# A change to a kernel

A Trainium2 kernel in Tile. Each change is traced through the code before it is run; then its result is given, and at the end why.

## The inputs

From the reference program:

~~~python
D_MODEL = 1024
BATCH = 1
SEQ = 256
DEPTH = 2
MIX_WIDTH = D_MODEL
GM_HEADS = 4
GM_WIDTH = MIX_WIDTH // 2
GM_HEAD_DIM = GM_WIDTH // GM_HEADS
GM_CHUNK = 128
GLA_HEADS = 4
GLA_WIDTH = MIX_WIDTH - GM_WIDTH
GLA_DV = GLA_WIDTH // GLA_HEADS
GLA_KEY_WIDTH = GLA_WIDTH // 2
GLA_DK = GLA_KEY_WIDTH // GLA_HEADS
GLA_GATE_RANK = 16
GLA_TAU = 16.0
GLA_CHUNK = 64
IN_COLS = 2 * GM_WIDTH + 2 * GLA_KEY_WIDTH + 2 * GLA_WIDTH + GLA_GATE_RANK
D_FF = 2816
N_EXPERTS = 8
TOP_K = 2
D_FF_EXPERT = 3584
N_DENSE = (DEPTH + 1) // 2
N_MOE = DEPTH // 2
LN_EPS = 1e-5
RMS_EPS = 1e-6
DEEPNORM_ALPHA = (2 * DEPTH) ** 0.25
DEEPNORM_BETA = (8 * DEPTH) ** -0.25
kernel_name = 'hybrid_gmlp_gla_deepnorm_moe'
_drawn_inputs = setup_inputs
def setup_inputs(seed: int = 0) -> dict:
    key = jax.random.key(seed)
    ks = jax.random.split(key, 22)
    nrm = jax.random.normal
    f32 = jnp.float32
    D = D_MODEL
    return {
        'x': nrm(ks[0], (BATCH, SEQ, D), f32),
        'w_in': nrm(ks[1], (DEPTH, D, IN_COLS), f32) * D ** -0.5,
        'gm_ws': nrm(ks[2], (DEPTH, GM_HEADS, GM_CHUNK, GM_CHUNK), f32) * GM_CHUNK ** -0.5,
        'gm_bs': 1.0 + 0.1 * nrm(ks[3], (DEPTH, GM_HEADS, GM_CHUNK), f32),
        'gm_ln_g': 1.0 + 0.1 * nrm(ks[4], (DEPTH, GM_WIDTH), f32),
        'gm_ln_b': 0.02 * nrm(ks[5], (DEPTH, GM_WIDTH), f32),
        'gla_wa2': nrm(ks[6], (DEPTH, GLA_GATE_RANK, GLA_KEY_WIDTH), f32) * GLA_GATE_RANK ** -0.5,
        'gla_ba': 0.1 * nrm(ks[7], (DEPTH, GLA_KEY_WIDTH), f32),
        'gla_norm_g': 1.0 + 0.1 * nrm(ks[8], (DEPTH, GLA_WIDTH), f32),
        'w_out': nrm(ks[9], (DEPTH, MIX_WIDTH, D), f32) * MIX_WIDTH ** -0.5 * DEEPNORM_BETA,
        'ln_mix_g': 1.0 + 0.1 * nrm(ks[10], (DEPTH, D), f32),
        'ln_mix_b': 0.02 * nrm(ks[11], (DEPTH, D), f32),
        'ffn_w_gate': nrm(ks[12], (N_DENSE, D, D_FF), f32) * D ** -0.5,
        'ffn_w_up': nrm(ks[13], (N_DENSE, D, D_FF), f32) * D ** -0.5,
        'ffn_w_down': nrm(ks[14], (N_DENSE, D_FF, D), f32) * D_FF ** -0.5 * DEEPNORM_BETA,
        'router_w': nrm(ks[15], (N_MOE, D, N_EXPERTS), f32) * D ** -0.5,
        'exp_w_gate': nrm(ks[16], (N_MOE, N_EXPERTS, D, D_FF_EXPERT), f32) * D ** -0.5,
        'exp_w_up': nrm(ks[17], (N_MOE, N_EXPERTS, D, D_FF_EXPERT), f32) * D ** -0.5,
        'exp_w_down': nrm(ks[18], (N_MOE, N_EXPERTS, D_FF_EXPERT, D), f32) * D_FF_EXPERT ** -0.5 * DEEPNORM_BETA,
        'ln_ffn_g': 1.0 + 0.1 * nrm(ks[19], (DEPTH, D), f32),
        'ln_ffn_b': 0.02 * nrm(ks[20], (DEPTH, D), f32),
    }
def setup_inputs(seed=0):
    import zlib
    import numpy as np
    out = dict(_drawn_inputs(seed))
    spreads = {}
    factors = {'gm_ln_b': 8.0, 'gla_ba': 5.099}
    for name, (base, spread) in spreads.items():
        noise = np.random.default_rng([zlib.crc32(name.encode()), seed]).standard_normal(out[name].shape)
        drawn = base * np.exp(spread * noise) if base else spread * noise
        out[name] = __import__('jax').numpy.asarray(drawn.astype(out[name].dtype))
    for name, factor in factors.items():
        out[name] = (out[name] * factor).astype(out[name].dtype)
    return out
~~~

## The kernel

This version passes the check below.

~~~python
from contextlib import ExitStack
import concourse.bass as bass
import concourse.tile as tile
from concourse import mybir
from concourse.masks import make_identity
from concourse._compat import with_exitstack
F32 = mybir.dt.float32
F32R = mybir.dt.float32r
I32 = mybir.dt.int32
AF = mybir.ActivationFunctionType
ALU = mybir.AluOpType
AX = mybir.AxisListType
P = 128
D = 1024
KT = D // P
DEPTH = 2
H = 4
FF = 2816
FE = 3584
NE = 8
ALPHA = float((2 * DEPTH) ** 0.25)
LN_EPS = 1e-5
RMS_EPS = 1e-6
TAU = 16.0
NS = 16
NX = 2
NR = 6
NC = 3
NQ = 5
NB2 = 10
NB1 = 7
NBT = 15
LEAD = 18
LEAD_E = 8
@with_exitstack
def trunk(ctx: ExitStack, tc: tile.TileContext, x, w_in, gm_ws, gm_bs, gm_ln_g, gm_ln_b, gla_wa2, gla_ba,
          gla_norm_g, w_out, ln_mix_g, ln_mix_b, ffn_g, ffn_u, ffn_d, router_w, exp_g, exp_u, exp_d,
          ln_ffn_g, ln_ffn_b, out):
    nc = tc.nc
    x = x[0]
    out = out[0]
    const = ctx.enter_context(tc.tile_pool(name="const", bufs=1))
    wt = ctx.enter_context(tc.tile_pool(name="wt", bufs=1))
    act = ctx.enter_context(tc.tile_pool(name="act", bufs=2))
    mix_only = ctx.enter_context(ExitStack())
    mix = mix_only.enter_context(tc.tile_pool(name="mix", bufs=1))
    ps_y = ctx.enter_context(tc.tile_pool(name="psy", bufs=4, space=bass.MemoryType.PSUM))
    ps_w = ctx.enter_context(tc.tile_pool(name="psw", bufs=4, space=bass.MemoryType.PSUM))
    def f4(name, dt=F32, shape=(P, D)):
        return act.tile(list(shape), dt, tag="f4", name=name, bufs=2)
    def s2(name, dt=F32, shape=(P, 512)):
        return act.tile(list(shape), dt, tag="s2", name=name, bufs=NB2)
    def s1(name, dt=F32, shape=(P, 256)):
        return mix.tile(list(shape), dt, tag="s1", name=name, bufs=NB1)
    def tiny(name, n, dt=F32):
        return act.tile([P, n], dt, tag="tiny", name=name, bufs=NBT, padded_shape=[P, 32])
    def psy(name, shape=(P, 512), dt=F32):
        return ps_y.tile(list(shape), dt, tag="y", name=name)
    def psw(name, shape=(P, 512), dt=F32):
        return ps_w.tile(list(shape), dt, tag="w", name=name)
    ctx.enter_context(tc.manual_schedule())
    xf = [f4(f"xin{tb}") for tb in range(2)]
    nc.sync.dma_start(xf[0], x[0:P, :])
    warm = const.tile([P, 1], F32, name="warm")
    nc.vector.memset(warm, 0.0)
    nc.scalar.activation(warm, warm, AF.Gelu)
    ident = const.tile([P, P], F32, name="ident")
    make_identity(nc, ident)
    tri = s2("tri")[:, 0:P]
    nc.gpsimd.memset(tri, 1.0 / TAU)
    nc.gpsimd.affine_select(tri, tri, pattern=[[1, P]], compare_op=ALU.is_ge, fill=0.0, base=0,
                            channel_multiplier=-1)
    nc.gpsimd.memset(tri[0:64, 64:128], 0.0)
    suf = s2("suf")[:, 0:P]
    nc.gpsimd.memset(suf, 1.0 / TAU)
    nc.gpsimd.affine_select(suf, suf, pattern=[[-1, P]], compare_op=ALU.is_ge, fill=0.0, base=-1,
                            channel_multiplier=1)
    nc.gpsimd.memset(suf[64:128, 0:64], 0.0)
    cmask = const.tile([P, 2], F32, name="cmask")
    nc.gpsimd.memset(cmask, 0.0)
    nc.gpsimd.memset(cmask[0:64, 0:1], 1.0)
    nc.gpsimd.memset(cmask[64:128, 1:2], 1.0)
    tri_r = mix.tile([P, P], F32R, name="tri_r")
    nc.vector.tensor_copy(tri_r, tri)
    suf_r = mix.tile([P, P], F32R, name="suf_r")
    nc.vector.tensor_copy(suf_r, suf)
    cind_r = const.tile([P, 2], F32R, name="cind_r")
    nc.vector.tensor_scalar(cind_r, cmask, 1.0 / TAU, None, op0=ALU.mult)
    mask_i = tri_r.bitcast(I32)
    mhalf = const.tile([P, 4], F32, name="mhalf")
    nc.gpsimd.memset(mhalf, -0.5)
    qbd = []
    scT = []
    for tb in range(2):
        t = mix.tile([P, 2, 2, P], F32, name=f"qbd{tb}")
        nc.gpsimd.memset(t, 0.0)
        qbd.append(t)
        t = mix.tile([P, H, P], F32, name=f"scT{tb}")
        nc.gpsimd.memset(t, 0.0)
        scT.append(t)
    idle = list(range(NS))
    room = [wt] * NS
    class Stream:
        def __init__(self):
            self.plan, self.index, self.parts, self.raw, self.held = [], {}, {}, {}, {}
            self.loaded = self.split = self.freed = 0
            self.hold = False
            self.now = self.at = 0
            self.lead, self.reserve = LEAD, NR
        def add(self, key, src, a, b, pieces=1, ticks=4):
            self.index[key] = len(self.plan)
            self.plan.append((src, a, b, pieces, self.at))
            self.at += ticks
        def cols(self, key, w, c0, n, pieces=(1, 1), ticks=None):
            v = w[:, c0:c0 + n].rearrange("(k p) n -> p k n", p=P)
            kk = 2048 // n
            for u in range(KT // kk):
                self.add((*key, u), v[:, u * kk:u * kk + kk, :], kk, n, pieces[u], ticks or kk)
        def rows(self, key, w, r0, ticks=4):
            self.add(key, w[r0:r0 + 256, :].rearrange("(k p) n -> p k n", p=P), 2, D, 1, ticks)
        def slot(self, name, dt, a, b):
            n = idle.pop(0)
            t = room[n].tile([P, 2048], dt, tag=f"w{n}", name=name)
            return t[:, 0:a * b].rearrange("p (a b) -> p a b", a=a), n
        def load(self):
            i = self.loaded
            src, a, b, pieces, _ = self.plan[i]
            self.raw[i] = r, _ = self.slot(f"r{i}", F32, a, b)
            n = a // pieces
            for q in range(0, a, n):
                nc.sync.dma_start(r[:, q:q + n, :], src[:, q:q + n, :])
            self.loaded += 1
        def convert(self):
            for _ in self.converting():
                pass
        def converting(self):
            i = self.split
            src, a, b, pieces, _ = self.plan[i]
            if i == self.loaded:
                self.load()
            r, slot = self.raw.pop(i)
            h, sh = self.slot(f"h{i}", F32R, a, b)
            l, sl = self.slot(f"l{i}", F32R, a, b)
            n = a // pieces
            for q in range(0, a, n):
                split(h[:, q:q + n, :], l[:, q:q + n, :], r[:, q:q + n, :])
                yield
            idle.append(slot)
            self.parts[i] = h, l
            self.held[i] = sh, sl
            self.split += 1
        def pump(self, most=100, lead=None):
            lead = lead or self.lead
            while True:
                while self.loaded < len(self.plan) and (
                        len(idle) > 1 + max(0, self.freed + self.reserve - self.split)):
                    self.load()
                if not most or self.split == len(self.plan) or len(idle) < 2:
                    break
                if self.plan[self.split][4] > self.now + lead:
                    break
                self.convert()
                most -= 1
        def get(self, key):
            i = self.index[key]
            while self.split <= i:
                self.convert()
            return self.parts[i]
        def free(self, key):
            assert self.index[key] == self.freed, (key, self.index[key], self.freed)
            self.parts.pop(self.freed)
            idle.extend(self.held.pop(self.freed))
            self.freed += 1
    W = Stream()
    class Task:
        def __init__(self, gen):
            self.gen, self.wait, self.over = gen, 0, False
            side.append(self)
            self.step()
        def step(self):
            try:
                self.wait = next(self.gen)
            except StopIteration:
                self.over = True
        def finish(self):
            while not self.over:
                self.step()
    side = []
    def tick(n=1):
        for _ in range(n):
            for t in list(side):
                if not t.over:
                    t.wait -= 1
                    if t.wait <= 0:
                        t.step()
            side[:] = [t for t in side if not t.over]
            W.now += 1
            W.pump(0 if W.hold else 100)
    def mm3(ps, xh, xl, wh, wl, start, stop):
        nc.tensor.matmul(ps, xh, wh, start=start, stop=False)
        nc.tensor.matmul(ps, xh, wl, start=False, stop=False)
        nc.tensor.matmul(ps, xl, wh, start=False, stop=stop)
    def split(dst_h, dst_l, src):
        nc.scalar.activation(dst_h, src, AF.Copy)
        nc.vector.tensor_tensor(dst_l, src, dst_h.bitcast(F32), op=ALU.subtract)
    def bcast(v, n):
        return v.rearrange("(o n) -> o n", o=1).broadcast_to([P, n])
    def load_gb(g, b, nm):
        r = []
        for v, n in ((g, "g"), (b, "b")):
            r.append([])
            for hf in range(2):
                t = s2(f"{n}{nm}{hf}")
                nc.gpsimd.dma_start(t, bcast(v[hf * 512:hf * 512 + 512], 512))
                r[-1].append(t)
        return r
    def rsqrt(dst, src, eps, n):
        nc.vector.tensor_scalar(dst, src, eps, None, op0=ALU.add)
        nc.gpsimd.tensor_tensor(dst, dst, mhalf[:, 0:n], op=ALU.pow)
    def norm(y, st, gt, bt, nm):
        mv = tiny(f"mv{nm}", 2)
        nc.vector.bn_aggr(mv, st)
        rs = tiny(f"rs{nm}", 1)
        rsqrt(rs, mv[:, 1:2], LN_EPS, 1)
        for hf in range(2):
            s = slice(hf * 512, hf * 512 + 512)
            nc.vector.scalar_tensor_tensor(y[:, s], y[:, s], mv[:, 0:1], gt[hf], op0=ALU.subtract, op1=ALU.mult)
            nc.vector.scalar_tensor_tensor(y[:, s], y[:, s], rs, bt[hf], op0=ALU.mult, op1=ALU.add)
    def to_T(tb, nm, xT):
        xh = act.tile([P, KT, P], F32R, tag="xh", name=f"xh{nm}{tb}")
        xl = act.tile([P, KT, P], F32R, tag="xl", name=f"xl{nm}{tb}")
        xT[tb] = xh, xl
        for hf in range(2):
            tp = psw(f"tp{nm}{tb}{hf}", (P, 4, P))
            for j in range(4):
                c = (hf * 4 + j) * P
                nc.tensor.transpose(tp[:, j, :], xf[tb][:, c:c + P], ident)
            split(xh[:, hf * 4:hf * 4 + 4, :], xl[:, hf * 4:hf * 4 + 4, :], tp)
            if hf == 0:
                yield 2
    def ln_T(py, tb, gb, nm, xT, lag, release):
        W.hold = True
        st = tiny(f"st{nm}{tb}", 12)
        for hf in range(2):
            s = slice(hf * 512, hf * 512 + 512)
            nc.vector.scalar_tensor_tensor(xf[tb][:, s], xf[tb][:, s], ALPHA, py[tb][hf], op0=ALU.mult, op1=ALU.add)
            nc.vector.bn_stats(st[:, hf * 6:hf * 6 + 6], xf[tb][:, s])
        norm(xf[tb], st, *gb, f"{nm}{tb}")
        if tb == 1:
            W.pump(1, 100)
        yield lag
        yield from to_T(tb, nm, xT)
        if release:
            W.hold = False
            W.pump()
    def boundary(mm, py, gb, nm, xT, release=True):
        W.lead = 100
        mm(0)
        W.lead = LEAD
        t0 = Task(ln_T(py, 0, gb, nm, xT, 8, False))
        mm(1)
        t0.finish()
        return Task(ln_T(py, 1, gb, nm, xT, 10, release))
    def products(keys, xT, n, nm, done, ready=None, paired=False):
        if paired:
            for i, key in enumerate(keys):
                ps = [psw(f"{nm}{i}{tb}") for tb in range(2)]
                for u in range(2):
                    wh, wl = W.get((*key, u))
                    for tb in range(2):
                        xh, xl = xT[tb]
                        for j in range(4):
                            k = 4 * u + j
                            mm3(ps[tb], xh[:, k, :], xl[:, k, :], wh[:, j, :], wl[:, j, :], k == 0, k == KT - 1)
                            tick()
                        if u == 1:
                            done(i, tb, ps[tb])
                    W.free((*key, u))
            return
        for tb in range(2):
            if tb == 1 and ready is not None:
                ready.finish()
            for i, key in enumerate(keys):
                p = psw(f"{nm}{i}{tb}")
                kk = 2048 // n
                for u in range(KT // kk):
                    wh, wl = W.get((*key, u))
                    xh, xl = xT[tb]
                    for j in range(kk):
                        k = u * kk + j
                        mm3(p[:, 0:n], xh[:, k, :], xl[:, k, :], wh[:, j, :], wl[:, j, :], k == 0, k == KT - 1)
                        tick()
                    if tb == 1:
                        W.free((*key, u))
                done(i, tb, p)
    def transposed_parts(sg, nm, kt):
        tp = psw(f"th{nm}", (P, 4, P))
        for j in range(kt):
            nc.tensor.transpose(tp[:, j, :], sg[:, j * P:(j + 1) * P], ident)
        ch = act.tile([P, 4, P], F32R, tag="ch", name=f"ch{nm}", bufs=4)
        cl = act.tile([P, 4, P], F32R, tag="cl", name=f"cl{nm}", bufs=4)
        split(ch[:, 0:kt, :], cl[:, 0:kt, :], tp[:, 0:kt, :])
        return ch, cl
    def row_mm(py, key, ck, cl, first, last):
        wh, wl = W.get(key)
        for j in range(2):
            for hf in range(2):
                s = slice(hf * 512, hf * 512 + 512)
                mm3(py[hf], ck[:, j, :], cl[:, j, :], wh[:, j, s], wl[:, j, s], first and j == 0, last and j == 1)
            tick(2)
    wa_h, wa_l, wa2 = [], [], []
    stage = const.tile([P, P], F32, name="stage")
    nc.gpsimd.memset(stage, 0.0)
    cols = const.tile([P, H * DEPTH], F32, name="cols")
    def column_vectors():
        stp = psy("stp", (P, P))
        nc.tensor.transpose(stp, stage, ident)
        nc.vector.tensor_copy(cols, stp[:, 0:H * DEPTH])
    def bs_col(l, h):
        return cols[:, H * l + h:H * l + h + 1]
    def small_weights(l, queue, lag):
        t = s2(f"wa{l}", F32, (P, KT, 16))
        queue.dma_start(t, w_in[l, :, 2560:2576].rearrange("(k p) n -> p k n", p=P))
        t2 = mix.tile([17, 256], F32, tag="wa2", name=f"wa2_{l}")
        queue.dma_start(t2[0:16, :], gla_wa2[l])
        queue.dma_start(t2[16:17, :], gla_ba[l:l + 1, :])
        th = mix.tile([P, KT, 16], F32R, tag="wah", name=f"wah{l}")
        tl = mix.tile([P, KT, 16], F32R, tag="wal", name=f"wal{l}")
        yield lag
        split(th, tl, t)
        wa_h.append(th)
        wa_l.append(tl)
        wa2.append(t2)
    rw_h = const.tile([P, KT, NE], F32R, name="rw_h")
    rw_l = const.tile([P, KT, NE], F32R, name="rw_l")
    def router_weights():
        t = s2("rw", F32, (P, KT, NE))
        nc.gpsimd.dma_start(t, router_w[0].rearrange("(k p) n -> p k n", p=P))
        yield 40
        split(rw_h, rw_l, t)
    def mixer_plan(l):
        if l == 0:
            W.cols(("qk", l), w_in[l], 1024, 512, (4, 2), 8)
            W.cols(("v", l), w_in[l], 1536, 512, ticks=8)
        else:
            W.cols(("qk", l), w_in[l], 1024, 512)
            W.cols(("v", l), w_in[l], 1536, 512)
            W.at += 16
        W.cols(("gv", l), w_in[l], 512, 512)
        W.cols(("gu", l), w_in[l], 0, 512)
        W.at += 16
        W.cols(("og", l), w_in[l], 2048, 512)
        W.at += 8
        W.rows(("wo", l, 0), w_out[l], 0, 8)
        for u in range(1, 4):
            W.rows(("wo", l, u), w_out[l], u * 256)
        W.at += 12
    def mixer_small(l, queue):
        gmg = s2(f"gmg{l}")
        gmb = s2(f"gmb{l}")
        wsn = s2(f"wsn{l}", F32, (P, H, P))
        ngb = s2(f"ngb{l}")
        queue.dma_start(gmg, bcast(gm_ln_g[l], 512))
        queue.dma_start(gmb, bcast(gm_ln_b[l], 512))
        queue.dma_start(wsn, gm_ws[l].rearrange("h t s -> t h s"))
        queue.dma_start(ngb, bcast(gla_norm_g[l], 512))
        nc.gpsimd.affine_select(wsn, wsn, pattern=[[0, H], [-1, P]], compare_op=ALU.is_ge, fill=0.0, base=0,
                                channel_multiplier=1)
        return gmg, gmb, wsn, ngb
    def mixer(l, xT, small, ready, nxT):
        gmg, gmb, wsn, ngb = small
        wsT = s2(f"wsT{l}", F32, (P, H, P))
        pms = [None, None]
        cat = [[None, None], [None, None]]
        tasks = {}
        def gated(i, tb, p):
            if i == 0:
                tasks["gv", tb] = Task(gated_v(tb, p))
            else:
                tasks["gu", tb] = Task(gated_u(tb, p))
        def gated_v(tb, p):
            gv = s2(f"gv{l}{tb}")
            nc.scalar.activation(gv, p, AF.Gelu)
            st = tiny(f"gst{l}{tb}", 24)
            mv = tiny(f"gmv{l}{tb}", 8)
            rs = tiny(f"grs{l}{tb}", 4)
            for h in range(H):
                nc.vector.bn_stats(st[:, h * 6:h * 6 + 6], gv[:, h * P:(h + 1) * P])
            for h in range(H):
                nc.vector.bn_aggr(mv[:, 2 * h:2 * h + 2], st[:, h * 6:h * 6 + 6])
            rsqrt(rs, mv.rearrange("p (h t) -> p h t", t=2)[:, :, 1], LN_EPS, 4)
            for h in range(H):
                s = slice(h * P, (h + 1) * P)
                nc.vector.scalar_tensor_tensor(gv[:, s], gv[:, s], mv[:, 2 * h:2 * h + 1], gmg[:, s],
                                               op0=ALU.subtract, op1=ALU.mult)
            for h in range(H):
                s = slice(h * P, (h + 1) * P)
                nc.vector.scalar_tensor_tensor(gv[:, s], gv[:, s], rs[:, h:h + 1], gmb[:, s],
                                               op0=ALU.mult, op1=ALU.add)
            if tb == 0:
                yield 4
                if l == 0:
                    column_vectors()
                tp = psy(f"wst{l}", (P, H, P))
                for h in range(H):
                    nc.tensor.transpose(tp[:, h, :], wsn[:, h, :], ident)
                nc.scalar.activation(wsT, tp, AF.Copy)
                yield 8
            else:
                yield 12
            pm = psy(f"pm{l}{tb}", (P, H, P))
            for h in range(H):
                nc.tensor.matmul(pm[:, h, :], wsT[:, h, :], gv[:, h * P:(h + 1) * P], start=True, stop=True)
            pms[tb] = pm
        def gated_u(tb, p):
            gu = s2(f"gu{l}{tb}")
            nc.scalar.activation(gu, p, AF.Gelu)
            yield 5
            tasks["gv", tb].finish()
            for h in range(H):
                s = slice(h * P, (h + 1) * P)
                nc.vector.scalar_tensor_tensor(gu[:, s], pms[tb][:, h, :], bs_col(l, h), gu[:, s],
                                               op0=ALU.add, op1=ALU.mult)
            yield 4
            cat[tb][0] = transposed_parts(gu, f"a{l}{tb}", 4)
        pqk = [None, None]
        vs = [None, None]
        ons = [None, None]
        def attend(i, tb, p):
            if i == 0:
                pqk[tb] = p
            else:
                vs[tb] = s2(f"v{l}{tb}")
                nc.scalar.activation(vs[tb], p, AF.Copy)
        def attention():
            yield 5 if l else 14
            z = psy(f"z{l}", (P, 2, 256))
            for tb in range(2):
                if tb == 1:
                    yield 6
                    if ready is not None:
                        ready.finish()
                xh, xl = xT[tb]
                pa = psy(f"pa{l}{tb}", (16, P))
                for k in range(KT):
                    mm3(pa, wa_h[l][:, k, :], wa_l[l][:, k, :], xh[:, k, :], xl[:, k, :], k == 0, k == KT - 1)
                aT = s1(f"aT{l}{tb}", F32, (17, P))
                nc.gpsimd.memset(aT, 1.0)
                nc.vector.tensor_copy(aT[0:16, :], pa)
                yield 5
                nc.tensor.matmul(z[:, tb, :], aT, wa2[l], start=True, stop=True)
            e = s2(f"e{l}", F32, (P, 2, 256))
            lh = s2(f"lh{l}", F32R, (P, 2, 256))
            ll = s2(f"ll{l}", F32R, (P, 2, 256))
            nc.scalar.activation(e, z, AF.Abs)
            nc.scalar.activation(e, e, AF.Exp, scale=-1.0)
            nc.scalar.activation(e, e, AF.Ln, bias=1.0)
            nc.vector.scalar_tensor_tensor(e, z, 0.0, e, op0=ALU.min, op1=ALU.subtract)
            split(lh, ll, e)
            yield 12
            pd = psy(f"pd{l}", (P, 2, 4))
            ebss, einvs = [], []
            for tb in range(2):
                pb = psy(f"pb{l}{tb}")
                for i, m in enumerate((tri_r, suf_r)):
                    o = pb[:, i * 256:i * 256 + 256]
                    nc.tensor.matmul(o, m, lh[:, tb, :], start=True, stop=False)
                    nc.tensor.matmul(o, m, ll[:, tb, :], start=False, stop=True)
                for p in range(2):
                    o = pd[:, tb, p * 2:p * 2 + 2]
                    nc.tensor.matmul(o, lh[:, tb, p * P:p * P + P], cind_r, start=True, stop=False)
                    nc.tensor.matmul(o, ll[:, tb, p * P:p * P + P], cind_r, start=False, stop=True)
                ebs = s2(f"ebs{l}{tb}")
                nc.scalar.activation(ebs, pb, AF.Exp)
                einv = s1(f"einv{l}{tb}")
                nc.scalar.activation(einv, pb[:, 0:256], AF.Exp, scale=-1.0)
                ebss.append(ebs)
                einvs.append(einv)
            dec = tiny(f"dec{l}", 8)
            nc.scalar.activation(dec, pd.rearrange("p a b -> p (a b)"), AF.Exp)
            yield 3
            qks, kdms, kTs = [], [], []
            for tb in range(2):
                ebs = ebss[tb]
                nc.vector.scalar_tensor_tensor(ebs[:, 0:256], pqk[tb][:, 0:256], 0.125, ebs[:, 0:256],
                                               op0=ALU.mult, op1=ALU.mult)
                kdm = s2(f"kdm{l}{tb}", F32, (P, 2, 256))
                for c in range(2):
                    if tb == 1 and c == 1:
                        continue
                    nc.vector.scalar_tensor_tensor(kdm[:, c, :], pqk[tb][:, 256:512], cmask[:, c:c + 1],
                                                   ebs[:, 256:512], op0=ALU.mult, op1=ALU.mult)
                nc.vector.tensor_tensor(ebs[:, 256:512], pqk[tb][:, 256:512], einvs[tb], op=ALU.mult)
                qks.append(ebs)
                kdms.append(kdm)
            for tb in range(2):
                yield 4
                pt = psy(f"qkT{l}{tb}")
                for j in range(4):
                    nc.tensor.transpose(pt[:, j * P:(j + 1) * P], qks[tb][:, j * P:(j + 1) * P], ident)
                kT = s1(f"kT{l}{tb}", F32, (P, 2, P))
                nc.scalar.activation(kT.rearrange("p a b -> p (a b)"), pt[:, 256:512], AF.Copy)
                for hh in range(2):
                    r = slice(64 * hh, 64 * hh + 64)
                    nc.scalar.activation(qbd[tb][r, :, hh, :], pt[r, 0:256].rearrange("p (a b) -> p a b", a=2),
                                         AF.Copy)
                kTs.append(kT)
            S = [None] * 4
            for c in range(3):
                tb = c // 2
                pk = psy(f"kv{l}{c}", (P, 2, 256))
                for p in range(2):
                    nc.tensor.matmul(pk[:, p, :], kdms[tb][:, c % 2, p * P:p * P + P],
                                     vs[tb][:, p * 256:p * 256 + 256], start=True, stop=True)
                s = s1(f"S{l}{c}", F32, (P, 2, P))
                for hh in range(2):
                    r = slice(64 * hh, 64 * hh + 64)
                    if c == 0:
                        nc.vector.tensor_copy(s[r], pk[r, :, hh * P:hh * P + P])
                    else:
                        for p in range(2):
                            d = tb * 4 + p * 2 + c % 2
                            nc.vector.scalar_tensor_tensor(s[r, p, :], S[c][r, p, :], dec[r, d:d + 1],
                                                           pk[r, p, hh * P:hh * P + P], op0=ALU.mult, op1=ALU.add)
                S[c + 1] = s
                yield 2
            for tb in range(2):
                psc = psy(f"sc{l}{tb}", (P, H, P))
                for p in range(2):
                    nc.tensor.matmul(psc[:, 2 * p:2 * p + 2, :], kTs[tb][:, p, :], qbd[tb][:, p, :, :],
                                     start=True, stop=True)
                nc.vector.copy_predicated(scT[tb], mask_i.unsqueeze(1).to_broadcast([P, H, P]), psc)
            for tb in range(2):
                yield 3
                po = psy(f"o{l}{tb}", (P, H, P))
                for h in range(H):
                    p, hh = divmod(h, 2)
                    for c in (2 * tb, 2 * tb + 1):
                        r = slice(64 * (c % 2), 64 * (c % 2) + 64)
                        nc.tensor.matmul(po[r, h, :], scT[tb][:, h, r], vs[tb][:, h * P:(h + 1) * P], start=True,
                                         stop=c == 0)
                        if c > 0:
                            nc.tensor.matmul(po[r, h, :], qbd[tb][:, p, hh, r], S[c][:, p, :], start=False, stop=True)
                sq = s2(f"sq{l}{tb}", F32, (P, H, P))
                nc.scalar.activation(sq, po, AF.Square)
                ms = tiny(f"ms{l}{tb}", 4)
                nc.vector.tensor_reduce(ms, sq, axis=AX.X, op=ALU.add)
                nc.vector.tensor_scalar(ms, ms, 1.0 / P, RMS_EPS, op0=ALU.mult, op1=ALU.add)
                nc.gpsimd.tensor_tensor(ms, ms, mhalf, op=ALU.pow)
                on = sq
                for h in range(H):
                    nc.vector.scalar_tensor_tensor(on[:, h, :], po[:, h, :], ms[:, h:h + 1],
                                                   ngb[:, h * P:(h + 1) * P], op0=ALU.mult, op1=ALU.mult)
                ons[tb] = on
        def out_gate(i, tb, p):
            tasks["og", tb] = Task(gate_o(tb, p))
        def gate_o(tb, p):
            sg = s2(f"sg{l}{tb}")
            nc.scalar.activation(sg, p, AF.Silu)
            tasks["att"].finish()
            nc.vector.tensor_tensor(sg, ons[tb].rearrange("p a b -> p (a b)"), sg, op=ALU.mult)
            yield 3
            cat[tb][1] = transposed_parts(sg, f"b{l}{tb}", 4)
        tasks["att"] = Task(attention())
        products([("qk", l), ("v", l)], xT, 512, f"qv{l}", attend, ready, l == 0)
        products([("gv", l), ("gu", l)], xT, 512, f"gm{l}", gated)
        products([("og", l)], xT, 512, f"og{l}", out_gate)
        if l == DEPTH - 1:
            mix_only.close()
            more = ctx.enter_context(tc.tile_pool(name="more", bufs=1))
            room.extend([more] * NX)
            idle.extend(range(NS, NS + NX))
        gb = load_gb(ln_mix_g[l], ln_mix_b[l], f"mix{l}")
        py = [[psy(f"wo{l}{tb}{hf}") for hf in range(2)] for tb in range(2)]
        def out_mm(u, tb):
            tasks["gu", tb].finish()
            if u >= 2:
                tasks["og", tb].finish()
            ch, cl = cat[tb][u // 2]
            s = slice(2 * (u % 2), 2 * (u % 2) + 2)
            row_mm(py[tb], ("wo", l, u), ch[:, s, :], cl[:, s, :], u == 0, u == 3)
            if tb == 1:
                W.free(("wo", l, u))
        out_mm(0, 0)
        out_mm(0, 1)
        return boundary(lambda tb: [out_mm(u, tb) for u in (1, 2, 3)], py, gb, f"m{l}", nxT,
                        l + 1 < DEPTH)
    def hidden(pg, pu, nm, n):
        sg = s2(f"sg{nm}")
        nc.scalar.activation(sg[:, 0:n], pg[:, 0:n], AF.Silu)
        nc.vector.tensor_tensor(sg[:, 0:n], pu[:, 0:n], sg[:, 0:n], op=ALU.mult)
        return sg
    GROUPS = [(c, min(512, FF - c)) for c in range(0, FF, 512)]
    def ffn_plan():
        for g, (c0, n) in enumerate(GROUPS):
            W.cols(("fg", g), ffn_g[0], c0, n)
            W.cols(("fu", g), ffn_u[0], c0, n)
            W.at += 16
            if 0 < g < len(GROUPS) - 1:
                for u in range(2):
                    W.rows(("fd", 2 * g - 2 + u), ffn_d[0], ((g - 1) * 2 + u) * 256, 8)
        for u in range(FF // 256 - 3, FF // 256):
            W.rows(("fd", u), ffn_d[0], u * 256)
        W.at += 12
    def ffn(xT, ready, nxT, between):
        nu = FF // 256
        py = [[psy(f"fy{tb}{hf}") for hf in range(2)] for tb in range(2)]
        hT = {}
        def down(u, tb):
            if (u // 2, tb, 0) in hT:
                hT[u // 2, tb, 0].finish()
            ch, cl = hT[u // 2, tb]
            s = slice(2 * (u % 2), 2 * (u % 2) + 2)
            row_mm(py[tb], ("fd", u), ch[:, s, :], cl[:, s, :], u == 0, u == nu - 1)
            if tb == 1:
                W.free(("fd", u))
        for g, (c0, n) in enumerate(GROUPS):
            pgs = {}
            def finish(tb, pu, g=g, n=n):
                sg = hidden(pgs[tb], pu, f"f{g}{tb}", n)
                yield 4
                hT[g, tb] = transposed_parts(sg, f"f{g}{tb}", n // P)
            def done(i, tb, p):
                if i == 0:
                    pgs[tb] = p
                else:
                    hT[g, tb, 0] = Task(finish(tb, p))
            products([("fg", g), ("fu", g)], xT, n, f"f{g}", done, ready if g == 0 else None)
            if g in between:
                between[g]()
            if 0 < g < len(GROUPS) - 1:
                for u in (2 * g - 2, 2 * g - 1):
                    for tb in range(2):
                        down(u, tb)
        gb = load_gb(ln_ffn_g[0], ln_ffn_b[0], "ffn0")
        return boundary(lambda tb: [down(u, tb) for u in range(nu - 3, nu)], py, gb, "f", nxT)
    NG = FE // 512
    def moe_plan():
        for e in range(NE):
            for g in range(NG):
                W.cols(("eg", e, g), exp_g[0, e], g * 512, 512)
                W.cols(("eu", e, g), exp_u[0, e], g * 512, 512)
                if e + g == 0:
                    W.at += 16
                if e + g:
                    pe, pg = (e, g - 1) if g else (e - 1, NG - 1)
                    for u in range(2):
                        W.rows(("ed", pe, pg, u), exp_d[0, pe], (pg * 2 + u) * 256)
        for u in range(2):
            W.rows(("ed", NE - 1, NG - 1, u), exp_d[0, NE - 1], ((NG - 1) * 2 + u) * 256)
    def moe_constants():
        iota = const.tile([P, P], F32, name="iota")
        nc.gpsimd.iota(iota, pattern=[[1, P]], base=0, channel_multiplier=0, allow_small_or_imprecise_dtypes=True)
        pri = const.tile([P, NE], F32, name="pri")
        nc.gpsimd.iota(pri, pattern=[[-1, NE]], base=NE, channel_multiplier=0, allow_small_or_imprecise_dtypes=True)
        ut = const.tile([P, P], F32, name="ut")
        nc.gpsimd.memset(ut, 1.0)
        nc.gpsimd.affine_select(ut, ut, pattern=[[1, P]], compare_op=ALU.is_ge, fill=0.0, base=-1,
                                channel_multiplier=-1)
        ones = const.tile([P, P], F32, name="ones")
        nc.gpsimd.memset(ones, 1.0)
        ecst = const.tile([P, 2], F32, name="ecst")
        nc.gpsimd.memset(ecst, 2.718281828459045)
        return iota, pri, ut, ones, ecst
    def moe(xT, ready, consts):
        iota, pri, ut, ones, ecst = consts
        lg = const.tile([P, 2, NE], F32, name="lg")
        plt = psy("plt", (P, 2, NE))
        lTs = []
        def logits(tb):
            xh, xl = xT[tb]
            pl = psy(f"lg{tb}", (NE, P))
            for k in range(KT):
                mm3(pl, rw_h[:, k, :], rw_l[:, k, :], xh[:, k, :], xl[:, k, :], k == 0, k == KT - 1)
            lT = s2(f"lT{tb}", F32, (NE, P))
            nc.scalar.activation(lT, pl, AF.Copy)
            lTs.append(lT)
        def bc(t):
            return t.to_broadcast([P, 2, NE])
        pri_b = pri.unsqueeze(1).to_broadcast([P, 2, NE])
        def first_max(src, nm):
            m = const.tile([P, 2, 1], F32, name=f"m{nm}")
            nc.vector.tensor_reduce(m, src, axis=AX.X, op=ALU.max)
            q = const.tile([P, 2, NE], F32, name=f"q{nm}")
            nc.vector.tensor_tensor(q, src, bc(m), op=ALU.is_equal)
            nc.vector.tensor_tensor(q, q, pri_b, op=ALU.mult)
            r = const.tile([P, 2, 1], F32, name=f"r{nm}")
            nc.vector.tensor_reduce(r, q, axis=AX.X, op=ALU.max)
            nc.vector.tensor_tensor(q, q, bc(r), op=ALU.is_equal)
            return m, q
        sel = const.tile([P, 2, NE], F32, name="sel")
        rk = const.tile([P, 2, NE], F32, name="rk")
        gates = const.tile([P, 2, NE], F32, name="gates")
        cnt_i = const.tile([P, 1], I32, name="cnt_i")
        x2 = [[None, None], [None, None]]
        def parts_of_x(tb):
            for part in range(2):
                x2[tb][part] = [s2(f"x2{part}{tb}{hf}", F32R) for hf in range(2)]
            for hf in range(2):
                split(x2[tb][0][hf], x2[tb][1][hf], xf[tb][:, hf * 512:hf * 512 + 512])
        def routing():
            yield 2
            logits(0)
            yield 14
            ready.finish()
            parts_of_x(0)
            logits(1)
            parts_of_x(1)
            yield 2
            for tb in range(2):
                nc.tensor.transpose(plt[:, tb, :], lTs[tb], ident[0:NE, 0:NE])
            nc.vector.tensor_copy(lg, plt)
            m1, oh1 = first_max(lg, "1")
            lg2 = const.tile([P, 2, NE], F32, name="lg2")
            nc.vector.scalar_tensor_tensor(lg2, oh1, -3.0e38, lg, op0=ALU.mult, op1=ALU.add)
            m2, oh2 = first_max(lg2, "2")
            nc.vector.tensor_tensor(sel, oh1, oh2, op=ALU.add)
            W.pump(1, 100)
            yield 6
            pr = psy("pr", (P, 2, NE))
            nc.tensor.matmul(pr[:, 0, :], ut, sel[:, 0, :], start=True, stop=True)
            nc.tensor.matmul(pr[:, 1, :], ut, sel[:, 1, :], start=True, stop=False)
            nc.tensor.matmul(pr[:, 1, :], ones, sel[:, 0, :], start=False, stop=True)
            pc = psy("pc", (P, NE))
            for tb in range(2):
                nc.tensor.matmul(pc, ones, sel[:, tb, :], start=tb == 0, stop=tb == 1)
            nc.vector.scalar_tensor_tensor(rk, pr, 1.0, sel, op0=ALU.add, op1=ALU.mult)
            nc.vector.tensor_scalar(rk, rk, -1.0, None, op0=ALU.add)
            experts[0].one_hot()
            W.pump(1, 100)
            yield 3
            yield from experts[0].gather()
            W.hold = False
            yield 60
            cnt = const.tile([P, 1], F32, name="cnt")
            nc.vector.tensor_reduce(cnt, pc, axis=AX.X, op=ALU.max)
            nc.vector.tensor_copy(cnt_i, cnt)
            w12 = const.tile([P, 2, 2], F32, name="w12")
            dl = const.tile([P, 2], F32, name="dl")
            nc.vector.tensor_tensor(dl, m2[:, :, 0], m1[:, :, 0], op=ALU.subtract)
            nc.gpsimd.tensor_tensor(dl, ecst, dl, op=ALU.pow)
            nc.vector.tensor_scalar(w12[:, 0, :], dl, 1.0, None, op0=ALU.add)
            nc.vector.reciprocal(w12[:, 0, :], w12[:, 0, :])
            nc.vector.tensor_tensor(w12[:, 1, :], dl, w12[:, 0, :], op=ALU.mult)
            for tb in range(2):
                nc.vector.tensor_scalar(gates[:, tb, :], oh1[:, tb, :], w12[:, 0, tb:tb + 1], None, op0=ALU.mult)
                nc.vector.scalar_tensor_tensor(gates[:, tb, :], oh2[:, tb, :], w12[:, 1, tb:tb + 1], gates[:, tb, :],
                                               op0=ALU.mult, op1=ALU.add)
                nc.vector.tensor_scalar(xf[tb], xf[tb], ALPHA, None, op0=ALU.mult)
        class Expert:
            def __init__(self, nm, rank, gate):
                self.nm, self.rank, self.gate = nm, rank, gate
                self.hT = {}
            def one_hot(self):
                nm = self.nm
                self.oh = act.tile([P, 2, P], F32R, tag="oh", name=f"oh{nm}")
                for tb in range(2):
                    nc.vector.tensor_scalar(self.oh[:, tb, :], iota, self.rank(tb), None, op0=ALU.is_equal)
            def pick(self, p, src):
                for j in range(4):
                    n = 0
                    for tb in range(2):
                        for part in range(2):
                            nc.tensor.matmul(p[:, j, :], src(tb, part, j), self.oh[:, tb, :], start=n == 0,
                                             stop=n == 3)
                            n += 1
            def gather_from_scratch(self):
                self.one_hot()
                yield 4
                yield from self.gather()
            def gather(self):
                nm = self.nm
                tp = psw(f"oht{nm}", (P, 2, P))
                for tb in range(2):
                    nc.tensor.transpose(tp[:, tb, :], self.oh[:, tb, :].bitcast(F32), ident)
                self.pt = act.tile([P, 2, P], F32R, tag="pt", name=f"pt{nm}")
                nc.scalar.activation(self.pt, tp, AF.Copy)
                xh = act.tile([P, KT, P], F32R, tag="xh", name=f"exh{nm}")
                xl = act.tile([P, KT, P], F32R, tag="xl", name=f"exl{nm}")
                self.x = xh, xl
                for hf in range(2):
                    p = psw(f"gx{nm}{hf}", (P, 4, P))
                    self.pick(p, lambda tb, part, j: x2[tb][part][hf][:, j * P:(j + 1) * P])
                    split(xh[:, hf * 4:hf * 4 + 4, :], xl[:, hf * 4:hf * 4 + 4, :], p)
                    if hf == 0:
                        yield 2
            def product(self, units, nm):
                xh, xl = self.x
                p = psw(nm)
                for u, ((wh, wl), free) in enumerate(units):
                    for j in range(4):
                        k = 4 * u + j
                        mm3(p, xh[:, k, :], xl[:, k, :], wh[:, j, :], wl[:, j, :], k == 0, k == KT - 1)
                        tick()
                    free()
                return p
            def finish(self, g, pg, pu):
                sg = hidden(pg, pu, f"e{self.nm}{g}", 512)
                yield 13
                self.hT[g] = transposed_parts(sg, f"e{self.nm}{g}", 4)
            def down(self, g, units):
                if g == 0:
                    self.y = [psy(f"ey{self.nm}{hf}") for hf in range(2)]
                ch, cl = self.hT[g]
                for u, ((wh, wl), free) in enumerate(units):
                    for j in range(2):
                        k = 2 * u + j
                        for hf in range(2):
                            s = slice(hf * 512, hf * 512 + 512)
                            mm3(self.y[hf], ch[:, k, :], cl[:, k, :], wh[:, j, s], wl[:, j, s],
                                g == 0 and k == 0, g == NG - 1 and k == 3)
                        tick(2)
                    free()
            def scatter(self):
                yp = []
                for hf in range(2):
                    yh = act.tile([P, 512], F32R, tag="ch", name=f"yh{self.nm}{hf}", bufs=4)
                    yl = act.tile([P, 512], F32R, tag="cl", name=f"yl{self.nm}{hf}", bufs=4)
                    split(yh, yl, self.y[hf])
                    yp.append((yh, yl))
                yield 3
                for hf in range(2):
                    yh, yl = yp[hf]
                    s = slice(hf * 512, hf * 512 + 512)
                    for tb in range(2):
                        p = psw(f"sc{self.nm}{hf}{tb}")
                        nc.tensor.matmul(p, self.pt[:, tb, :], yh, start=True, stop=False)
                        nc.tensor.matmul(p, self.pt[:, tb, :], yl, start=False, stop=True)
                        nc.vector.scalar_tensor_tensor(xf[tb][:, s], p, self.gate(tb), xf[tb][:, s],
                                                       op0=ALU.mult, op1=ALU.add)
                    yield 2
        def stream(keys):
            for key in keys:
                yield W.get(key), lambda: W.free(key)
        experts = [Expert(str(e), lambda tb, e=e: rk[:, tb, e:e + 1], lambda tb, e=e: gates[:, tb, e:e + 1])
                   for e in range(NE)]
        pgs = {}
        first = [None, None]
        tasks = {}
        def first_done(i, tb, p):
            if i == 0:
                pgs[tb] = p
                return
            sg = hidden(pgs[tb], p, f"e0_{tb}", 512)
            first[tb] = [act.tile([P, 512], F32R, tag=t, name=f"{t}e{tb}", bufs=4) for t in ("ch", "cl")]
            split(*first[tb], sg)
        W.reserve = NQ
        tasks["route"] = Task(routing())
        products([("eg", 0, 0), ("eu", 0, 0)], xT, 512, "e0", first_done, ready)
        while W.hold:
            tasks["route"].step()
        W.lead, W.reserve = LEAD_E, NC
        def first_hidden():
            yield 4
            p = psw("gh", (P, 4, P))
            experts[0].pick(p, lambda tb, part, j: first[tb][part][:, j * P:(j + 1) * P])
            ch = act.tile([P, 4, P], F32R, tag="ch", name="che0f", bufs=4)
            cl = act.tile([P, 4, P], F32R, tag="cl", name="cle0f", bufs=4)
            split(ch, cl, p)
            experts[0].hT[0] = ch, cl
        prev = (experts[0], 0)
        hidden_tasks = {}
        for e, ex in enumerate(experts):
            for g in range(NG):
                if (e, g) == (0, 0):
                    continue
                if g == 0:
                    tasks["gather", e].finish()
                pg = ex.product(stream([("eg", e, g, u) for u in range(2)]), f"eg{e}{g}")
                if (e, g) == (0, 1):
                    hidden_tasks[0, 0] = Task(first_hidden())
                pu = ex.product(stream([("eu", e, g, u) for u in range(2)]), f"eu{e}{g}")
                task = Task(ex.finish(g, pg, pu))
                px, pgr = prev
                if (int(px.nm), pgr) in hidden_tasks:
                    hidden_tasks[int(px.nm), pgr].finish()
                px.down(pgr, stream([("ed", int(px.nm), pgr, u) for u in range(2)]))
                if pgr == NG - 1:
                    Task(px.scatter())
                prev = (ex, g)
                hidden_tasks[e, g] = task
                if g == NG - 3 and e + 1 < NE:
                    tasks["gather", e + 1] = Task(experts[e + 1].gather_from_scratch())
        px, pgr = prev
        hidden_tasks[NE - 1, NG - 1].finish()
        px.down(pgr, stream([("ed", int(px.nm), pgr, u) for u in range(2)]))
        Task(px.scatter()).finish()
        most = nc.values_load(cnt_i[0:1, 0:1], min_val=0, max_val=2 * P)
        with tc.If(most > P):
            num = const.tile([P, 1], F32, name="num")
            nc.vector.memset(num, 0.0)
            eid = const.tile([P, NE], F32, name="eid")
            nc.vector.tensor_scalar(eid, pri, -1.0, float(NE), op0=ALU.mult, op1=ALU.add)
            with tc.For_i(0, NE) as ei:
                mine = tiny("mine", NE)
                nc.vector.tensor_scalar(mine, eid, num, None, op0=ALU.is_equal)
                rg = tiny("rg", 4)
                for i, t in enumerate((rk, gates)):
                    for tb in range(2):
                        pick = tiny(f"pick{i}{tb}", NE)
                        nc.vector.tensor_tensor(pick, t[:, tb, :], mine, op=ALU.mult)
                        nc.vector.tensor_reduce(rg[:, i * 2 + tb:i * 2 + tb + 1], pick, axis=AX.X, op=ALU.add)
                nc.vector.tensor_scalar(rg[:, 0:2], rg[:, 0:2], float(-P), None, op0=ALU.add)
                nc.vector.tensor_scalar(num, num, 1.0, None, op0=ALU.add)
                def w(t):
                    return t[0, bass.ds(ei, 1)].rearrange("o a b -> (o a) b")
                def units(plan):
                    own = Stream()
                    plan(own)
                    for key in list(own.index):
                        yield own.get(key), lambda: own.free(key)
                def cols_of(t, g):
                    return units(lambda o: o.cols((), w(t), g * 512, 512))
                def rows_of(g):
                    return units(lambda o: [o.rows((u,), w(exp_d), (g * 2 + u) * 256) for u in range(2)])
                ex = Expert("z", lambda tb: rg[:, tb:tb + 1], lambda tb: rg[:, 2 + tb:3 + tb])
                Task(ex.gather_from_scratch()).finish()
                for g in range(NG):
                    pg = ex.product(cols_of(exp_g, g), f"egz{g}")
                    pu = ex.product(cols_of(exp_u, g), f"euz{g}")
                    Task(ex.finish(g, pg, pu)).finish()
                    ex.down(g, rows_of(g))
                Task(ex.scatter()).finish()
    mixer_plan(0)
    ffn_plan()
    mixer_plan(1)
    moe_plan()
    W.load()
    nc.sync.dma_start(xf[1], x[P:2 * P, :])
    W.load()
    wa = small_weights(0, nc.sync, 0)
    next(wa)
    W.load()
    for l in range(DEPTH):
        nc.sync.dma_start(stage[H * l:H * l + H, :], gm_bs[l])
    small = mixer_small(0, nc.sync)
    pre = psy("pre", (P, P))
    for _ in range(14):
        nc.tensor.transpose(pre, ident, ident)
    xT = [None, None]
    u0 = W.converting()
    next(u0)
    for _ in to_T(0, "in", xT):
        pass
    for _ in u0:
        pass
    for _ in to_T(1, "in", xT):
        pass
    W.convert()
    W.convert()
    for _ in wa:
        pass
    W.pump()
    nxT = [None, None]
    ready = mixer(0, xT, small, None, nxT)
    xT, nxT = nxT, [None, None]
    def small_of_1():
        small.append(mixer_small(1, nc.gpsimd))
    small = []
    ready = ffn(xT, ready, nxT, {0: lambda: Task(small_weights(1, nc.gpsimd, 40)), 1: lambda: Task(router_weights()),
                                 2: small_of_1})
    xT, nxT = nxT, [None, None]
    ready = mixer(1, xT, small[0], ready, nxT)
    consts = moe_constants()
    moe(nxT, ready, consts)
    gb = load_gb(ln_ffn_g[1], ln_ffn_b[1], "ffn1")
    for tb in range(2):
        st = tiny(f"stz{tb}", 12)
        for hf in range(2):
            nc.vector.bn_stats(st[:, hf * 6:hf * 6 + 6], xf[tb][:, hf * 512:hf * 512 + 512])
        norm(xf[tb], st, *gb, f"z{tb}")
        for hf in range(2):
            s = slice(hf * 512, hf * 512 + 512)
            nc.sync.dma_start(out[tb * P:(tb + 1) * P, s], xf[tb][:, s])
_INS = ['x', 'w_in', 'gm_ws', 'gm_bs', 'gm_ln_g', 'gm_ln_b', 'gla_wa2', 'gla_ba', 'gla_norm_g', 'w_out',
        'ln_mix_g', 'ln_mix_b', 'ffn_w_gate', 'ffn_w_up', 'ffn_w_down', 'router_w', 'exp_w_gate', 'exp_w_up',
        'exp_w_down', 'ln_ffn_g', 'ln_ffn_b']
def kernel(**inputs):
    import numpy as np
    import concourse.bacc as bacc
    from concourse.bass_utils import run_bass_kernel_spmd
    nc = bacc.Bacc("TRN2", target_bir_lowering=False, num_devices=1, dynamic_dma_scratch_size=4096)
    arrays, args = {}, []
    for name in _INS:
        a = np.ascontiguousarray(inputs[name])
        arrays[f"in_{name}"] = a
        args.append(nc.dram_tensor(f"in_{name}", a.shape, mybir.dt.from_np(a.dtype), kind="ExternalInput").ap())
    args.append(nc.dram_tensor("out_0", (1, 256, D), F32, kind="ExternalOutput").ap())
    with tile.TileContext(nc) as tc:
        trunk(tc, *args)
    r = run_bass_kernel_spmd(nc, [arrays], core_ids=[0])
    return r.results[0]["out_0"]
~~~

## The check

Each version is built for the chip and then run in the instruction-level simulator with its race detector on. The run must end, and the outputs must be finite and agree with the reference within bounds. A version can fail by a data race, a semaphore race, a deadlock, NaN or inf, wrong values, a read of memory that it has not written, or a refusal by the build. The simulator fills memory that was never written with NaN and refuses most reads of bytes that still belong to an earlier tile. Tile gives a tile its slot at its first write; tiles of one tag take their slots in the order in which the code first writes them, while other ready work may be reordered; a deadlock over slots is found when the kernel is built.

## Change 1, to the kernel above

~~~diff
--- before.py
+++ after.py
@@ -30,6 +30,7 @@
 NB2 = 10
 NB1 = 7
 NBT = 15
+YH = 13
 LEAD = 18
 LEAD_E = 8
 @with_exitstack
@@ -205,13 +206,13 @@
         nc.vector.tensor_tensor(dst_l, src, dst_h.bitcast(F32), op=ALU.subtract)
     def bcast(v, n):
         return v.rearrange("(o n) -> o n", o=1).broadcast_to([P, n])
-    def load_gb(g, b, nm):
+    def load_gb(g, b, nm, queue=nc.gpsimd):
         r = []
         for v, n in ((g, "g"), (b, "b")):
             r.append([])
             for hf in range(2):
                 t = s2(f"{n}{nm}{hf}")
-                nc.gpsimd.dma_start(t, bcast(v[hf * 512:hf * 512 + 512], 512))
+                queue.dma_start(t, bcast(v[hf * 512:hf * 512 + 512], 512))
                 r[-1].append(t)
         return r
     def rsqrt(dst, src, eps, n):
@@ -796,7 +797,7 @@
                 return p
             def finish(self, g, pg, pu):
                 sg = hidden(pg, pu, f"e{self.nm}{g}", 512)
-                yield 13
+                yield YH
                 self.hT[g] = transposed_parts(sg, f"e{self.nm}{g}", 4)
             def down(self, g, units):
                 if g == 0:
@@ -823,7 +824,7 @@
                     yh, yl = yp[hf]
                     s = slice(hf * 512, hf * 512 + 512)
                     for tb in range(2):
-                        p = psw(f"sc{self.nm}{hf}{tb}")
+                        p = (psw, psy)[hf](f"sc{self.nm}{hf}{tb}")
                         nc.tensor.matmul(p, self.pt[:, tb, :], yh, start=True, stop=False)
                         nc.tensor.matmul(p, self.pt[:, tb, :], yl, start=False, stop=True)
                         nc.vector.scalar_tensor_tensor(xf[tb][:, s], p, self.gate(tb), xf[tb][:, s],
@@ -881,6 +882,7 @@
                 hidden_tasks[e, g] = task
                 if g == NG - 3 and e + 1 < NE:
                     tasks["gather", e + 1] = Task(experts[e + 1].gather_from_scratch())
+        gb = load_gb(ln_ffn_g[1], ln_ffn_b[1], "ffn1", nc.sync)
         px, pgr = prev
         hidden_tasks[NE - 1, NG - 1].finish()
         px.down(pgr, stream([("ed", int(px.nm), pgr, u) for u in range(2)]))
@@ -921,6 +923,7 @@
                     Task(ex.finish(g, pg, pu)).finish()
                     ex.down(g, rows_of(g))
                 Task(ex.scatter()).finish()
+        return gb
     mixer_plan(0)
     ffn_plan()
     mixer_plan(1)
@@ -962,8 +965,7 @@
     xT, nxT = nxT, [None, None]
     ready = mixer(1, xT, small[0], ready, nxT)
     consts = moe_constants()
-    moe(nxT, ready, consts)
-    gb = load_gb(ln_ffn_g[1], ln_ffn_b[1], "ffn1")
+    gb = moe(nxT, ready, consts)
     for tb in range(2):
         st = tiny(f"stz{tb}", 12)
         for hf in range(2):
~~~

### Trace

1. The diff, hunk by hunk.
 - `YH = 13`: a new module constant.
 - `load_gb(..., queue=nc.gpsimd)`: the issuing queue becomes a parameter. It touches four `s2` tiles, `[P, 512]` F32.
 - `yield YH` replaces `yield 13` in `Expert.finish`.
 - `scatter`: `p` comes from `psw` for `hf` 0 and from `psy` for `hf` 1. It touches PSUM tags `w` and `y`, four banks each.
 - `gb = load_gb(..., "ffn1", nc.sync)` stands after the expert loop, ahead of the last `down`, the last `scatter` and the `tc.If`. It touches tag `s2`, `bufs=NB2` = 10.
 - `return gb` at the end of `moe`; the caller takes `gb = moe(...)` and its own later `load_gb` is gone.

2. `YH`. Is it bound when read, and does it change timing? `finish` resolves it as a module global, equal to 13. No timing change; this closes at once.

3. `queue=nc.gpsimd`. The default is evaluated when `def load_gb` runs, after `nc = tc.nc`. Calls for `mix0`, `mix1` and `ffn0` pass three arguments and stay on gpsimd. The new call uses `nc.sync`. The transfer is F32 to F32 with a partition-broadcast source, so it neither casts nor accumulates. The Trainium skill's DMA page ties cast and accumulate to GpSimd, and it allows a source to repeat. The operand is legal.

4. `return gb`. Does `moe` become a generator or lose the name? The `yield` lines belong to nested functions such as `routing` and `first_hidden`. `moe` has none of its own. `gb` is bound unconditionally outside the `tc.If`, and `norm(xf[tb], st, *gb, ...)` reads the same two lists of two tiles. The names close.

5. `scatter` and PSUM. For `hf` 1, two tiles of `[P, 512]` F32 fill one bank each in tag `y`.
 - Live `y` tiles around a scatter: `self.y` is two banks. Its readers are the two `split(yh, yl, self.y[hf])` calls, written before `yield 3`.
 - The two new tiles are first written after that, and each is read by its own `scalar_tensor_tensor` immediately after its matmuls.
 - The next expert's `self.y` is first written in its `down(0)`. In code that follows products of its g = 1, each with eight ticks, so the scatter's waits of 3 and 2 are done by then.
 - Worst sum: two old `y` plus two scatter tiles is four, and all are released by work already in the stream.
 - For the first expert, `plt` and `pr` were read long before. `pc` is read after `yield 60`. Six further units of the expert loop, each with 16 product ticks and 8 down ticks, run before the first scatter.
 Each matmul starts with `start=True` in a bank it owns alone, so no other group's bits are cleared. VectorE reads PSUM as its one PSUM tensor input. This hunk closes.

6. The moved load and tag `s2`. Which `s2` tiles are alive where `load_gb` now stands? `parts_of_x(tb)` writes `x2[tb][part] = [s2(...) for hf in range(2)]` for two values of `tb` and two of `part`. That is 2 × 2 × 2 = 8 tiles of tag `s2`. Tag `s2` has 10 slots, so 2 are left.

7. When are those eight released? Their reader is `self.pick(p, lambda tb, part, j: x2[tb][part][hf][...])` in `gather`.
 - Trips e = 1 to 7 read them through `tasks["gather", e]`.
 - The gather for e = 7 is created at e = 6, g = 4, and is the last read ahead of the `If`.
 - Inside `tc.If(most > P)`, within `tc.For_i(0, NE)`, `ex = Expert("z", ...)` runs `Task(ex.gather_from_scratch()).finish()`, which reaches `gather` and reads all eight again.
 A tile's release depends on every access to it, whether or not the branch is taken at run time. So the eight stay held until the loop in the `If` has ended.

8. Who uses the other two slots? During the expert loop, `hidden` allocates `sg = s2(...)` once per unit. Its last reader is the transpose in `transposed_parts`.
 - First trip of the g loop for e = 0: g = 1 writes one `sg`. The previous hidden goes through `first_hidden`, which takes no `s2` tile.
 - Middle trip, e = 3, g = 3: the `sg` of g = 2 is transposed after 13 ticks, or at the latest by `hidden_tasks[...].finish()`. One or two slots suffice.
 - Last trip, e = 7, g = 6: its `sg` is written by `hidden` when the `Task` starts. If 13 ticks have not passed, the transpose comes with `hidden_tasks[NE - 1, NG - 1].finish()`. The `down` of g = 5 gives only 8 ticks, so at `load_gb` that `sg` still awaits its transpose.
 State at `load_gb`: eight for `x2`, one for the last `sg`, one free.

9. The four new first writes are `gffn10`, `gffn11`, `bffn10` and `bffn11` by name pattern, each by a DMA on sync.
 - First: takes the free slot, 10 of 10 used.
 - Second: waits for the last `sg`. Its transposes are written later in the code but do not depend on any `s2` tile beyond that `sg`. Whether the builder can order that wait is left aside.
 - Third: needs another slot. Eight belong to `x2`, two to the first two `gb` tiles. Can one of those two come free? Both are read by `norm`, after `moe` returns and after the `If`. They stay held.
 - Fourth: the same.
 The demand is 8 + 4 = 12 slots against 10.

10. Could reordering save it by letting the `If` run ahead of the third load? The loop body holds `pg = ex.product(...)`, `ex.finish` and thus `hidden`, which writes another `s2` tile. Tiles of one tag are first written in code order, so that `sg` comes after the third and fourth `gb` tiles. The cycle is:
 - the third `gb` tile waits for the release of an `x2` tile;
 - that release waits for the end of the `For_i` in the `If`;
 - the loop needs its `sg` tile from tag `s2`;
 - that `sg` comes, in tag order, after the third `gb` tile.
 Nothing outside the cycle frees a slot.

11. Check against the previous placement. There `load_gb` came after `moe` returned, past the `If`. All eight `x2` tiles had lost their last reader and ten slots were available for four. Ahead of that, `lT0` and `lT1` plus eight `x2` make exactly 10, and the `lT` tiles are freed by the `plt` transposes without needing another `s2` tile. So ten slots suffice before the change, and the count agrees with `NB2 = 10`.

12. Does any other space help? `s2` is a tag in `act` with `bufs=NB2`, unchanged by the diff. Closing `mix_only` and opening `more` adds `w` slots only. Free SBUF elsewhere does not widen tag `s2`, so this is a shortage of slots and not a space overflow.

13. Weighing. The queue parameter, `YH`, the returned value and the alternated PSUM tags all close. The moved `load_gb` does not: it asks for four `s2` slots that must survive the `If`, while eight `x2` tiles must also survive into it, in a tag of ten. The cycle in step 10 holds on every schedule and does not depend on the data, because the build traces the `If` body regardless. The forecast is a slot deadlock, found when the kernel is built.

Verdict before the run: it deadlocks (chance of passing: 3 in 100).

### Result

The version deadlocked.

~~~text
DeadlockException: Deadlock detected!
Tile bffn10_10734 (needed by I-10735, InstDMACopy from kernel.py::215) is waiting for a slot of tag 's2' of pool 'act' (bufs=10); all of that tag's slots are held by gffn10_10730, gffn11_10732, x2000_3290, x2001_3291, x2010_3325, x2011_3326, x2100_3292, x2101_3293, x2110_3327, x2111_3328.
If the tiles on a line above must be live at the same time, raise bufs= for their tag or give some of them another tag.
  line 991, in kernel: with tile.TileContext(nc) as tc:
~~~

## Trying a fix

Steps 7 to 10 found it: the eight `x2` tiles and `gffn10`, `gffn11` hold all 10 slots of `s2` when `bffn10` needs one. The repair must keep the four vectors outside `s2` across the `If`; one idle 8 KiB weight slot holds them without new SBUF.

~~~diff
--- before.py
+++ after.py
@@ -207,10 +207,10 @@
     def bcast(v, n):
         return v.rearrange("(o n) -> o n", o=1).broadcast_to([P, n])
-    def load_gb(g, b, nm, queue=nc.gpsimd):
+    def load_gb(g, b, nm, queue=nc.gpsimd, own=None):
         r = []
-        for v, n in ((g, "g"), (b, "b")):
+        for i, (v, n) in enumerate(((g, "g"), (b, "b"))):
             r.append([])
             for hf in range(2):
-                t = s2(f"{n}{nm}{hf}")
+                t = s2(f"{n}{nm}{hf}") if own is None else own[:, 2 * i + hf, :]
                 queue.dma_start(t, bcast(v[hf * 512:hf * 512 + 512], 512))
                 r[-1].append(t)
@@ -883,5 +883,6 @@
                 if g == NG - 3 and e + 1 < NE:
                     tasks["gather", e + 1] = Task(experts[e + 1].gather_from_scratch())
-        gb = load_gb(ln_ffn_g[1], ln_ffn_b[1], "ffn1", nc.sync)
+        gb_own, _ = W.slot("gbffn1", F32, 4, 512)
+        gb = load_gb(ln_ffn_g[1], ln_ffn_b[1], "ffn1", nc.sync, gb_own)
         px, pgr = prev
         hidden_tasks[NE - 1, NG - 1].finish()
~~~

At the load, only the last two `ed` units can hold weight slots, at most four of 18, so `idle` is not empty. The popped slot never returns, leaving 17; a stream inside the `If` needs three at once. Tag `s2` again has two slots beside `x2` for hidden tiles. No SBUF is added. The remaining risk is the sync DMA outstanding across the `If`, or a fault in the PSUM alternation that the deadlock hid; both look small. Chance of passing: 90 in 100.

The patched version passed the check.

The run confirms that the whole patched version builds and passes the check; it was not run on a chip. It tested the weight slot, the sync queue and the alternated PSUM tags together, not each alone. The patch cures the fault: the early load stays and its tiles no longer ask for `s2`. It gives up one weight slot, so the streams inside the `If` have 17. "The repair must keep the four vectors outside `s2`" was too strong: the message also offers more `bufs`. That was not tried. The code shows no second place to mend.

## Why change 1 failed

The deciding rules are in the statement of the check: tiles of one tag are first written in code order, and a slot deadlock is found at the build. A tile is held at least until its last access, read or write, even when that access lies in a branch the data may never take. In the first kernel `load_gb` stood after `moe(nxT, ready, consts)`, so all eight `x2` tiles had had their last read.

On a chip. The build stops while the instructions are being ordered, so no program exists and nothing reaches a chip.

The trace in hindsight. The forecast was right, and steps 6 to 10 decided it.

Step 5 has two slips. "Six further units of the expert loop" run before the first scatter: it is seven, g = 1 to 6 of expert 0 and g = 0 of expert 1. "Each matmul starts with `start=True`": the `yl` matmul has `start=False` and adds to the `yh` one. Neither touches the verdict.

Step 9 left open whether the second tile's wait could be met. The result settles it, since `gffn11` holds a slot. The patched version passed with the PSUM alternation of step 5 left in place.

To carry over. When a load is moved ahead of a conditional block or loop, count the slots of its tag with every tile written ahead of the block whose last access, read or write, lies inside or behind it, the moved tiles among them. Add at least the tiles of that tag that the block itself must hold at once.
